# Building the per-channel output-gate broadcast tile by a DRAM round trip in place of tensor-engine broadcasts

A Trainium2 kernel in Tile, reviewed for correctness before it was run.

## The reference

~~~python
import jax, jax.numpy as jnp
from jax import lax
import numpy as np
D_MODEL = 1024
BATCH = 1
SEQ = 256
DEPTH = 2
N_A_LAYERS = DEPTH // 2
N_B_LAYERS = DEPTH - N_A_LAYERS
N_SUBLAYERS = 3
GLA_HEADS = 4
GLA_DK = D_MODEL // 2 // GLA_HEADS
GLA_DV = D_MODEL // GLA_HEADS
GLA_GATE_RANK = 16
GLA_TAU = 16.0
GLA_CHUNK = 64
MLA_HEADS = 8
QK_NOPE = 128
QK_ROPE = 64
V_HEAD = 128
KV_LORA = 256
Q_LORA = 384
ROPE_THETA = 10000.0
Q_BLOCK = 128
D_FF = 2816
EPS = 1e-6
MAX_POS_OFFSET = 1024
kernel_name = 'gla_mla_yoco_hybrid'
def rmsnorm(x, g):
    xf = x.astype(jnp.float32)
    y = xf * lax.rsqrt(jnp.mean(xf * xf, axis=-1, keepdims=True) + EPS)
    return (y * g.astype(jnp.float32)).astype(x.dtype)
def swiglu(h, w_gu, w_down):
    gate, up = jnp.split(h @ w_gu, 2, axis=-1)
    return (jax.nn.silu(gate) * up) @ w_down
def sublayer(x, shift, scale, gate, g_pre, g_post, fn, res_weight):
    h = rmsnorm(x, g_pre) * (1 + scale[:, None, :]) + shift[:, None, :]
    return x + res_weight * gate[:, None, :] * rmsnorm(fn(h), g_post)
def rope_tables(positions):
    inv_freq = ROPE_THETA ** (-jnp.arange(0, QK_ROPE, 2, dtype=jnp.float32) / QK_ROPE)
    ang = positions.astype(jnp.float32)[..., None] * inv_freq
    return jnp.cos(ang), jnp.sin(ang)
def apply_rope(x, cos, sin):
    cos = cos.astype(x.dtype)
    sin = sin.astype(x.dtype)
    x1, x2 = jnp.split(x, 2, axis=-1)
    return jnp.concatenate([x1 * cos - x2 * sin, x1 * sin + x2 * cos], axis=-1)
def gla_chunked(q, k, v, log_a):
    B, S, H, DK = q.shape
    C = GLA_CHUNK
    N = S // C
    f32 = jnp.float32
    def chunks(t):
        return t.astype(f32).reshape(B, N, C, H, t.shape[-1]).transpose(0, 3, 1, 2, 4)
    q, k, v, log_a = chunks(q) * DK ** -0.5, chunks(k), chunks(v), chunks(log_a)
    b = jnp.cumsum(log_a, axis=3)
    b_last = b[:, :, :, -1:, :]
    q_dec = q * jnp.exp(b)
    k_dec = k * jnp.exp(-b)
    causal = jnp.tril(jnp.ones((C, C), dtype=bool))
    att = jnp.where(causal, jnp.einsum('bhnid,bhnjd->bhnij', q_dec, k_dec), 0.0)
    o_intra = jnp.einsum('bhnij,bhnjv->bhniv', att, v)
    upd = jnp.einsum('bhncd,bhncv->bhndv', k * jnp.exp(b_last - b), v)
    decay = jnp.exp(b_last[:, :, :, 0, :])
    def step(state, inp):
        dec, u = inp
        return dec[..., None] * state + u, state
    s0 = jnp.zeros((B, H, DK, v.shape[-1]), f32)
    _, states = lax.scan(step, s0, (jnp.moveaxis(decay, 2, 0), jnp.moveaxis(upd, 2, 0)))
    states = jnp.moveaxis(states, 0, 2)
    o = o_intra + jnp.einsum('bhncd,bhndv->bhncv', q_dec, states)
    return o.transpose(0, 2, 3, 1, 4).reshape(B, S, H, v.shape[-1])
def gla_mixer(h, w_in, w_gate_up, b_gate, g_out, w_out):
    B, S, _ = h.shape
    kd = GLA_HEADS * GLA_DK
    vd = GLA_HEADS * GLA_DV
    q, k, v, g_low, r = jnp.split(h @ w_in, [kd, 2 * kd, 2 * kd + vd, 2 * kd + vd + GLA_GATE_RANK], axis=-1)
    log_a = jax.nn.log_sigmoid((g_low @ w_gate_up + b_gate).astype(jnp.float32)) / GLA_TAU
    o = gla_chunked(q.reshape(B, S, GLA_HEADS, GLA_DK), k.reshape(B, S, GLA_HEADS, GLA_DK),
                    v.reshape(B, S, GLA_HEADS, GLA_DV), log_a.reshape(B, S, GLA_HEADS, GLA_DK))
    o = rmsnorm(o, g_out).astype(h.dtype).reshape(B, S, vd)
    return (o * jax.nn.silu(r)) @ w_out
def mla_shared_kv(h, w_kv_a, g_kv, w_kv_b, cos, sin):
    B, S, _ = h.shape
    c_kv, k_pe = jnp.split(h @ w_kv_a, [KV_LORA], axis=-1)
    c_kv = rmsnorm(c_kv, g_kv)
    k_rope = apply_rope(k_pe, cos, sin)
    kv = (c_kv @ w_kv_b).reshape(B, S, MLA_HEADS, QK_NOPE + V_HEAD)
    k_nope, v = jnp.split(kv, [QK_NOPE], axis=-1)
    return k_nope, k_rope, v
def mla_mixer(h, k_nope, k_rope, v, w_dq, g_q, w_uq, w_out, cos, sin):
    B, S, _ = h.shape
    c_q = rmsnorm(h @ w_dq, g_q)
    q = (c_q @ w_uq).reshape(B, S, MLA_HEADS, QK_NOPE + QK_ROPE)
    q_nope, q_rope = jnp.split(q, [QK_NOPE], axis=-1)
    q_rope = apply_rope(q_rope, cos[:, :, None, :], sin[:, :, None, :])
    scale = (QK_NOPE + QK_ROPE) ** -0.5
    nb = S // Q_BLOCK
    qn_blocks = q_nope.reshape(B, nb, Q_BLOCK, MLA_HEADS, QK_NOPE).transpose(1, 0, 2, 3, 4)
    qr_blocks = q_rope.reshape(B, nb, Q_BLOCK, MLA_HEADS, QK_ROPE).transpose(1, 0, 2, 3, 4)
    key_pos = jnp.arange(S)
    neg = jnp.finfo(jnp.float32).min
    def attend(args):
        qn, qr, blk = args
        s = (jnp.einsum('bqhd,bkhd->bhqk', qn, k_nope) +
             jnp.einsum('bqhr,bkr->bhqk', qr, k_rope)).astype(jnp.float32) * scale
        q_pos = blk * Q_BLOCK + jnp.arange(Q_BLOCK)
        s = jnp.where(key_pos[None, :] <= q_pos[:, None], s, neg)
        p = jax.nn.softmax(s, axis=-1).astype(v.dtype)
        return jnp.einsum('bhqk,bkhv->bqhv', p, v)
    o = lax.map(attend, (qn_blocks, qr_blocks, jnp.arange(nb)))
    o = o.transpose(1, 0, 2, 3, 4).reshape(B, S, MLA_HEADS * V_HEAD)
    return o @ w_out
def setup_inputs(seed: int = 0) -> dict:
    key = jax.random.key(seed)
    ks = jax.random.split(key, 24)
    D = D_MODEL
    f32 = jnp.float32
    def w(k, shape, fan_in):
        return jax.random.normal(k, shape, f32) * fan_in ** -0.5
    def gain(k, shape):
        return 1.0 + 0.1 * jax.random.normal(k, shape, f32)
    def bias(k, shape):
        return 0.01 * jax.random.normal(k, shape, f32)
    gla_in_cols = 2 * GLA_HEADS * GLA_DK + 2 * GLA_HEADS * GLA_DV + GLA_GATE_RANK
    offsets = jax.random.randint(ks[2], (BATCH, 1), 0, MAX_POS_OFFSET, dtype=jnp.int32)
    return {
        'x': jax.random.normal(ks[0], (BATCH, SEQ, D), f32),
        'c': jax.random.normal(ks[1], (BATCH, D), f32),
        'positions': offsets + jnp.arange(SEQ, dtype=jnp.int32)[None, :],
        'cond_w': w(ks[3], (DEPTH, D, 3 * N_SUBLAYERS * D), D),
        'cond_b': bias(ks[4], (DEPTH, 3 * N_SUBLAYERS * D)),
        'norm_g': gain(ks[5], (DEPTH, N_SUBLAYERS, 2, D)),
        'ffn_w_gu': w(ks[6], (DEPTH, 2, D, 2 * D_FF), D),
        'ffn_w_down': w(ks[7], (DEPTH, 2, D_FF, D), D_FF),
        'gla_w_in': w(ks[8], (N_A_LAYERS, D, gla_in_cols), D),
        'gla_w_gate_up': w(ks[9], (N_A_LAYERS, GLA_GATE_RANK, GLA_HEADS * GLA_DK), GLA_GATE_RANK),
        'gla_b_gate': 0.1 * jax.random.normal(ks[10], (N_A_LAYERS, GLA_HEADS * GLA_DK), f32),
        'gla_g_out': gain(ks[11], (N_A_LAYERS, GLA_DV)),
        'gla_w_out': w(ks[12], (N_A_LAYERS, GLA_HEADS * GLA_DV, D), GLA_HEADS * GLA_DV),
        'kv_g_in': gain(ks[13], (D,)),
        'kv_cond_w': w(ks[14], (D, 2 * D), D),
        'kv_cond_b': bias(ks[15], (2 * D,)),
        'mla_w_kv_a': w(ks[16], (D, KV_LORA + QK_ROPE), D),
        'mla_g_kv': gain(ks[17], (KV_LORA,)),
        'mla_w_kv_b': w(ks[18], (KV_LORA, MLA_HEADS * (QK_NOPE + V_HEAD)), KV_LORA),
        'mla_w_dq': w(ks[19], (N_B_LAYERS, D, Q_LORA), D),
        'mla_g_q': gain(ks[20], (N_B_LAYERS, Q_LORA)),
        'mla_w_uq': w(ks[21], (N_B_LAYERS, Q_LORA, MLA_HEADS * (QK_NOPE + QK_ROPE)), Q_LORA),
        'mla_w_out': w(ks[22], (N_B_LAYERS, MLA_HEADS * V_HEAD, D), MLA_HEADS * V_HEAD),
    }
def reference(x, c, positions, cond_w, cond_b, norm_g, ffn_w_gu, ffn_w_down,
              gla_w_in, gla_w_gate_up, gla_b_gate, gla_g_out, gla_w_out,
              kv_g_in, kv_cond_w, kv_cond_b, mla_w_kv_a, mla_g_kv, mla_w_kv_b,
              mla_w_dq, mla_g_q, mla_w_uq, mla_w_out):
    cos, sin = rope_tables(positions)
    c_act = jax.nn.silu(c)
    k_nope = k_rope = v_shared = None
    for layer in range(DEPTH):
        mods = jnp.split(c_act @ cond_w[layer] + cond_b[layer], 3 * N_SUBLAYERS, axis=-1)
        g = norm_g[layer]
        x = sublayer(x, mods[0], mods[1], mods[2], g[0, 0], g[0, 1],
                     lambda h: swiglu(h, ffn_w_gu[layer, 0], ffn_w_down[layer, 0]), 0.5)
        if layer < N_A_LAYERS:
            i = layer
            x = sublayer(x, mods[3], mods[4], mods[5], g[1, 0], g[1, 1],
                         lambda h: gla_mixer(h, gla_w_in[i], gla_w_gate_up[i], gla_b_gate[i],
                                             gla_g_out[i], gla_w_out[i]), 1.0)
        else:
            i = layer - N_A_LAYERS
            x = sublayer(x, mods[3], mods[4], mods[5], g[1, 0], g[1, 1],
                         lambda h: mla_mixer(h, k_nope, k_rope, v_shared, mla_w_dq[i], mla_g_q[i],
                                             mla_w_uq[i], mla_w_out[i], cos, sin), 1.0)
        x = sublayer(x, mods[6], mods[7], mods[8], g[2, 0], g[2, 1],
                     lambda h: swiglu(h, ffn_w_gu[layer, 1], ffn_w_down[layer, 1]), 0.5)
        if layer == N_A_LAYERS - 1:
            kv_shift, kv_scale = jnp.split(c_act @ kv_cond_w + kv_cond_b, 2, axis=-1)
            h_kv = rmsnorm(x, kv_g_in) * (1 + kv_scale[:, None, :]) + kv_shift[:, None, :]
            k_nope, k_rope, v_shared = mla_shared_kv(h_kv, mla_w_kv_a, mla_g_kv, mla_w_kv_b, cos, sin)
    return x
_drawn_inputs = setup_inputs
def setup_inputs(seed=0):
    import zlib
    import numpy as np
    out = dict(_drawn_inputs(seed))
    spreads = {}
    factors = {'kv_cond_b': 8.0, 'mla_g_q': 4.422}
    for name, (base, spread) in spreads.items():
        noise = np.random.default_rng([zlib.crc32(name.encode()), seed]).standard_normal(out[name].shape)
        drawn = base * np.exp(spread * noise) if base else spread * noise
        out[name] = __import__('jax').numpy.asarray(drawn.astype(out[name].dtype))
    for name, factor in factors.items():
        out[name] = (out[name] * factor).astype(out[name].dtype)
    return out
~~~

## The kernel before

This version passed the check below.

Parts that the change does not touch are left out, as marked.

~~~python
from contextlib import ExitStack
import heapq
import numpy as np
import concourse.bass as bass
import concourse.tile as tile
from concourse import mybir
from concourse._compat import with_exitstack
F32 = mybir.dt.float32
F32R = mybir.dt.float32r
BF16 = mybir.dt.bfloat16
U8 = mybir.dt.uint8
I32 = mybir.dt.int32
AF = mybir.ActivationFunctionType
ALU = mybir.AluOpType
AX = mybir.AxisListType
P = 128
D = 1024
KT = D // P
NFF = 11
EPS = 1e-6
NEG = -3.0e38
TAU = 16.0
FFN, GLA, MLA = 0, 1, 2
SUBS = [(0, 0, FFN), (0, 1, GLA), (0, 2, FFN), (1, 0, FFN), (1, 1, MLA), (1, 2, FFN)]
LAGS = [10.2799, 7.2443, 9.4799, 6.9606, 4.9599, -4.7389]
CAPS = [32, 28, 26, 31, 30, 31]
CHAIN = -2.2125
SPLIT = [-2.0349, 10.708, -3.7217, -4.1519, 3.4987, -4.2215]
LOAD = 4.1553
SPANS = [74.4236, 65.0, 142.1562, 97.1863, 50.9282, 86.2791]
COND = 18.33
KV_SHIFT = 12.14
AT_ONCE = -1000.0
PATIENCE = 0.405
NW, NRAW, NCRAW = 34, 4, 4
# ... lines 36 to 38 left out
class Order:
    LATENCY = {
# ... lines 41 to 46 left out
    TABLE = {AF.Exp: 1, AF.Ln: 2, AF.Silu: 3, AF.Sin: 4}
    WRITES = ("out", "accum_out", "ap", "dst")
    def __init__(self, tc):
# ... lines 50 to 52 left out
        self.pos = [0.0, 0.0]
        self.off = None
        self.at = None
        self.shift = 0.0
# ... lines 57 to 62 left out
        self.tags = {}
        self.tile_tag = {}
        self.tile_ops = {}
    def tile(self, pool, shape, dt, name, tag, bufs):
        t = pool.tile(list(shape), dt, name=name, tag=tag, bufs=bufs)
        self.tags[tag] = bufs
        self.tile_tag[t.tensor.name] = tag
        return t
    class Engine:
# ... lines 72 to 77 left out
    @staticmethod
    def region(ap):
        dims = list(ap.ap)
        step = dims[0][0]
        lo = ap.offset % step if step else ap.offset
        hi = lo + sum(s * (n - 1) for s, n in dims[1:] if s > 0) + 1
        p0 = ap.offset // step if step else 0
        if str(ap.space).endswith(bass.MemoryType.PSUM):
            lo, hi = lo // 512 * 512, -(-hi // 512) * 512
        return p0, p0 + dims[0][1], lo, hi
    def cost(self, eng, method, outs, ins, kw):
        o = outs[0]
        n = 1
        for d in o.shape[1:]:
            n *= d
        psum = any(str(i.space).endswith(bass.MemoryType.PSUM) for i in ins)
        if method == "dma_start":
            src = kw["in_"]
# ... lines 96 to 102 left out
        if eng == "scalar":
            ptr = sum(1 for k in ("scale", "bias") if isinstance(kw.get(k), bass.AP))
            return 0.833e-3 * n + (0.05 if psum else 0.092) + 0.093 * ptr + (0.09 if "accum_out" in kw else 0.0)
        if eng == "gpsimd":
            return (0.464 + 0.165 * (n - 1)) if kw.get("op") == ALU.pow else 0.05 + 1e-3 * n
        ptr = 0.06 if any(isinstance(kw.get(k), bass.AP) for k in ("scalar", "scalar1", "scalar2")) \
            and (method == "tensor_scalar" or not psum) and method != "tensor_tensor_reduce" else 0.0
        if method in ("tensor_copy", "tensor_scalar", "memset") and not psum \
                and not str(o.space).endswith(bass.MemoryType.PSUM) and n > 1:
            return 0.521e-3 * n + 0.068 + ptr
        if method == "tensor_reduce":
            n = 1
            for d in ins[0].shape[1:]:
                n *= d
        if psum and method in ("tensor_reduce", "tensor_tensor", "copy_predicated"):
            return 1.042e-3 * n + 0.068
        return 1.042e-3 * n + ptr + (0.125 if psum else 0.068) + (0.07 if method == "tensor_tensor_reduce" else 0.0)
    def note(self, eng, method, args, kw):
        nc = self.nc
        names = {"matmul": ("out", "lhsT", "rhs"), "memset": ("ap", "constant")}.get(method, ("out", "in_"))
        kw = dict(zip(names, args), **kw)
        outs = [v for k, v in kw.items() if k in self.WRITES and isinstance(v, bass.AP)]
        ins = [v for k, v in kw.items() if k not in self.WRITES and isinstance(v, bass.AP)]
        op = Op()
        op.idx = len(self.ops)
        op.eng = "dma" if method == "dma_start" else eng
        op.fn = lambda: getattr(getattr(nc, eng), method)(**kw)
        op.table = self.TABLE.get(kw.get("func")) if eng == "scalar" else None
        op.cost = self.cost(eng, method, outs, ins, kw)
        h = self.h
        if self.at is not None:
            op.key = self.at
        else:
            op.key = self.pos[h] + LAGS[self.sub] * h + self.shift
            if eng == "tensor":
                self.pos[h] += op.cost
        if self.off is not None:
            op.key += self.off
        elif op.eng == "dma":
            op.key += LOAD
        elif eng != "tensor":
            op.key += CHAIN
        op.urgent = self.off is None or self.off == AT_ONCE
        op.cap = self.cap
        op.preds, op.tiles, op.first, op.prev, op.banks = {}, [], [], None, set()
        seen = set()
        for aps, write in ((ins, False), (outs, True)):
            for ap in aps:
                if str(ap.space).endswith(bass.MemoryType.DRAM):
                    continue
                name = ap.tensor.name
                r = self.region(ap)
                if eng != "tensor" and str(ap.space).endswith(bass.MemoryType.PSUM):
                    op.banks.update((name, b) for b in range(r[2], r[3], 512))
                hist = self.hist.setdefault(name, [])
                keep = []
                for e in hist:
                    (q, qr, qw) = e
                    if qr[0] < r[1] and r[0] < qr[1] and qr[2] < r[3] and r[2] < qr[3] and q is not op:
                        if write or qw:
                            op.preds[q.idx] = q
                        if write and r[0] <= qr[0] and qr[1] <= r[1] and r[2] <= qr[2] and qr[3] <= r[3]:
                            continue
                    keep.append(e)
                keep.append((op, r, write))
                self.hist[name] = keep
                if name in self.tile_tag and name not in seen:
                    seen.add(name)
                    if name not in self.tile_ops:
                        self.tile_ops[name] = 0
                        op.first.append(name)
                    self.tile_ops[name] += 1
                    op.tiles.append(name)
        if self.along is not None:
            self.tile_ops[self.along] = 0
            op.first.append(self.along)
        if method == "memset" and outs[0].tensor.name in self.tile_tag and self.ops:
            q = self.ops[-1]
            op.preds[q.idx] = q
        if self.queue is not None:
            q = self.last.get(self.queue)
            if q is not None:
                op.preds.setdefault(q.idx, q)
                op.prev = q
            self.last[self.queue] = op
        op.succ = []
        for q in op.preds.values():
            q.succ.append(op)
        op.left = len(op.preds)
        op.ready = 0.0
        self.ops.append(op)
    @staticmethod
    def latency(a, b):
        if b.eng == "dma":
            return 1.25
        return Order.LATENCY[a.eng].get(b.eng, 0.2)
    def issue(self):
# ... lines 200 to 213 left out
        while True:
            best = None
            for e in engines:
# ... lines 217 to 220 left out
                else:
                    continue
                if best is None or t < best[0]:
                    best = (t, e)
# ... lines 225 to 227 left out
            while pending[e] and pending[e][0][0] <= t + 1e-9:
                _, k, i, op = heapq.heappop(pending[e])
                heapq.heappush(avail[e], (k, i, op))
            if not avail[e]:
                continue
            free[e] = t
            k, i, op = heapq.heappop(avail[e])
            blocked = None
            need = {}
            for n in op.first:
                tag = self.tile_tag[n]
                need[tag] = need.get(tag, 0) + 1
            for tag, c in need.items():
                s = slots[tag]
                c += max(0, self.tags[tag] - op.cap) if op.cap is not None and tag == "w" else 0
                if len(s) < c:
                    blocked = (tag, None)
# ... lines 245 to 248 left out
            if blocked:
                if blocked[1] is None:
                    wait[blocked[0]].append(op)
                else:
                    heapq.heappush(pending[e], (blocked[1], k, i, op))
                continue
            after = 0.0
            for b in op.banks:
                q = bank.get(b)
                if q is not None and q.eng != e:
                    after = max(after, q.end + self.latency(q, op))
            if after > t + 1e-9:
                heapq.heappush(pending[e], (after, k, i, op))
                continue
            if op.cost > 0.5 and not op.urgent:
                soon = [p for p in pending[e] if p[3].urgent and p[0] <= t + PATIENCE]
                if soon:
                    heapq.heappush(avail[e], (k, i, op))
                    r, k, i, op = min(soon, key=lambda p: p[0])
                    free[e] = r
                    continue
            for n in op.first:
                slots[self.tile_tag[n]].pop(0)
            if op.table is not None and op.table != table:
                table, t = op.table, t + 1.28
            op.start, op.end = t, t + op.cost
# ... lines 275 to 278 left out
            for n in op.tiles:
                left[n] -= 1
                tag = self.tile_tag[n]
                first = 1.25 if tag in ("raw", "craw") else 0.27
                last[n] = max(last[n], op.end + (2.0 if e == "dma" else first))
                if left[n] == 0:
                    tag = self.tile_tag[n]
                    slots[tag].append(last[n])
                    slots[tag].sort()
# ... lines 288 to 295 left out
        if len(order) != len(self.ops):
            stuck = {t: len(w) for t, w in wait.items() if w}
            raise RuntimeError(f"no order: {len(order)} of {len(self.ops)} issued, waiting {stuck} at {t:.1f}")
        order.sort(key=lambda o: (o.start, o.idx))
        place = {o.idx: i for i, o in enumerate(order)}
        assert all(place[i] < place[o.idx] for o in order for i in o.preds)
        self.end = max(o.end for o in order)
        prev = {}
        for op in order:
            ins = op.fn().ins
            for tag in {self.tile_tag[n] for n in op.first}:
                if tag in prev and prev[tag].engine != ins.engine:
                    self.tc.add_manual_dep(
                        ins, prev[tag].name,
                        mybir.DependencyInfo(mybir.DependencyClass.NoSync, mybir.DependencyReason.DATA),
                        reason="tiles of one tag are given out in this order")
                prev[tag] = ins
class Pair:
    def __init__(self, banks):
        self.banks = banks
    def __getitem__(self, at):
        rows, cols = at
        n = cols.start // 512
        return self.banks[n][rows, cols.start - 512 * n:cols.stop - 512 * n]
def _cody_waite():
    two_pi = 2.0 * np.pi
    parts, rest = [], two_pi
    for _ in range(3):
        m, e = np.frexp(rest)
        part = np.ldexp(np.floor(m * 256.0) / 256.0, e)
        parts.append(float(np.float32(part)))
        rest -= part
    parts.append(float(np.float32(rest)))
    return parts
@with_exitstack
def trunk_kernel(ctx: ExitStack, tc: tile.TileContext, a: dict, out: bass.AP):
    order = Order(tc)
    class nc:
        vector, scalar, tensor = order.engine("vector"), order.engine("scalar"), order.engine("tensor")
        gpsimd, sync = order.engine("gpsimd"), order.engine("sync")
    PSUM = bass.MemoryType.PSUM
    const = ctx.enter_context(tc.tile_pool(name="const", bufs=1))
    pool = ctx.enter_context(tc.tile_pool(name="pool", bufs=1))
    small = ctx.enter_context(tc.tile_pool(name="small", bufs=8))
    psum = ctx.enter_context(tc.tile_pool(name="psum", bufs=2, space=PSUM))
    def wtile(name, dt=F32, shape=(P, 1024)):
        return order.tile(pool, shape, dt, name, "w", NW)
    def raw_tile(tag="raw", bufs=NRAW):
        return order.tile(pool, [P, 1024], F32, tag, tag, bufs)
    def yt():
        return Pair([order.tile(psum, [P, 512], F32, "y", f"y{order.h}", 2) for _ in range(2)])
    def ut():
        return order.tile(psum, [P, 512], F32, "u", f"u{order.h}", 1)
    def tt():
        return order.tile(psum, [P, 512], F32, "t", f"t{order.h}", 1)
    def st(n=8, name="st"):
        return order.tile(small, [P, n], F32, name, f"s{n}", 12)
    warm = const.tile([P, 8], F32, name="warm")
    nc.vector.memset(warm, 0.0)
    nc.scalar.activation(out=warm, in_=warm, func=AF.Silu)
    order.at = -2000.0
    x_sb = [const.tile([P, D], F32, name=f"x{h}") for h in range(2)]
    cact = const.tile([P, D], F32, name="cact")
    nc.sync.dma_start(out=x_sb[0], in_=a["x"][0])
    nc.sync.dma_start(out=cact, in_=a["c"].to_broadcast([P, D]))
    order.at = None
    nc.scalar.activation(out=cact, in_=cact, func=AF.Silu)
    order.at = -2000.0
    NCOL = a["cols"].shape[1]
    cols = const.tile([P, NCOL], F32, name="cols")
    for o, n in ((0, 24), (144, 16)):
        nc.sync.dma_start(out=cols[:, o:o + n], in_=a["cols"][:, o:o + n])
    order.at = -900.0
    for o, n in ((24, 120), (160, NCOL - 160)):
        nc.sync.dma_start(out=cols[:, o:o + n], in_=a["cols"][:, o:o + n])
    order.at = None
    for o in [72 * l + 24 * b + 8 for l in range(2) for b in range(3)] + [248]:
        nc.vector.tensor_scalar(out=cols[:, o:o + 8], in0=cols[:, o:o + 8], scalar1=1.0, scalar2=None, op0=ALU.add)
    C_CB, C_NG, C_KB, C_KG, C_GO, C_GQ, C_GKV = 0, 144, 240, 256, 264, 266, 269
    ident = const.tile([P, P], F32, name="ident")
    nc.gpsimd.memset(ident, 1.0)
    nc.gpsimd.affine_select(out=ident, in_=ident, pattern=[[-1, P]], compare_op=ALU.is_equal,
                            fill=0.0, base=0, channel_multiplier=1)
    junks = [const.tile([P, D], BF16, name=f"junk{i}") for i in range(2)]
    mhalf = const.tile([P, 8], F32, name="mhalf")
    nc.gpsimd.memset(mhalf, -0.5)
    L = {}
    def late_constants():
        tril = L["tril"] = const.tile([P, P], F32, name="tril")
        after = L["after"] = const.tile([P, P], F32, name="after")
        ind = L["ind"] = const.tile([P, 2], F32, name="ind")
# ... lines 387 to 397 left out
        keep = L["keep"] = const.tile([P, 4, P], U8, name="keep")
        for h in range(4):
            nc.vector.tensor_copy(out=keep[:, h, :], in_=tril)
        causal = L["causal"] = const.tile([P, P], F32, name="causal")
# ... lines 402 to 404 left out
        wgate = L["wgate"] = const.tile([17, 512], F32, name="wgate")
        nc.sync.dma_start(out=wgate, in_=a["gate_w"])
    cos_sb, sin_sb = [], []
    def rope_tables():
        invf = const.tile([P, 32], F32, name="invf")
        nc.sync.dma_start(out=invf, in_=a["inv_freq"].to_broadcast([P, 32]))
        c1, c2, c3, c4 = _cody_waite()
        magic = 12582912.0
        big = 4096.0
        for h in range(2):
            pi = st(1, "posi").bitcast(I32)
            nc.sync.dma_start(out=pi, in_=a["pos"][h])
            pf = st(1, "posf")
            nc.vector.tensor_copy(out=pf, in_=pi)
            r = const.tile([P, 32], F32, name=f"rot{h}")
            nc.vector.tensor_scalar(out=r, in0=invf, scalar1=pf, scalar2=None, op0=ALU.mult)
            k = const.tile([P, 32], F32, name=f"rotk{h}")
# ... lines 422 to 430 left out
            sn = const.tile([P, 32], F32, name=f"sin{h}")
            cs = const.tile([P, 32], F32, name=f"cos{h}")
# ... lines 433 to 440 left out
    def split(src, width, name):
        hi = wtile(f"{name}h", F32R, (P, width))
        lo = wtile(f"{name}l", F32R, (P, width))
        order.off, order.cap = SPLIT[order.sub], CAPS[order.sub]
        order.along, order.queue = lo.tensor.name, "split"
        nc.scalar.copy(out=hi, in_=src)
        order.along = order.queue = None
        nc.vector.tensor_tensor(out=lo, in0=src, in1=hi, op=ALU.subtract)
        order.off = order.cap = None
        return hi, lo
    def weights(key, src, widths):
        if key not in cache:
            got = []
            for t, w in enumerate(widths):
                raw = raw_tile()
                order.queue = "load"
                nc.sync.dma_start(out=raw[:, :w], in_=src[t])
                order.queue = None
                got.append(split(raw[:, :w], w, "w"))
# ... lines 460 to 465 left out
    mods = {}
    ready = {}
    def cond_pair(key, src, dests, first=None):
        if key not in mods:
            mods[key] = const.tile([P, 16 if key == "kv" else 24], F32, name=f"mods_{key}")
        for t, (dc, bc) in enumerate(dests):
            v = raw_tile("craw", NCRAW)
            was = order.at
            if first is not None:
                order.at = first + t
            nc.sync.dma_start(out=v, in_=src[t])
            order.at = was
            nc.vector.tensor_tensor_reduce(out=v, in0=v, in1=cact, scale=1.0, scalar=cols[:, bc:bc + 1],
                                           op0=ALU.mult, op1=ALU.add, accum_out=mods[key][:, dc:dc + 1])
    def times_gain(key, j, n, g):
        m = mods[key][:, 8 + j:8 + j + n]
        nc.vector.tensor_tensor(out=m, in0=m, in1=cols[:, g + j:g + j + n], op=ALU.mult)
    def cond_ss(s):
        layer, sub, _ = SUBS[s]
        o = C_CB + layer * 72 + sub * 24
        g = C_NG + (layer * 3 + sub) * 16
        for j in range(8):
            yield lambda j=j: cond_pair(s, a["cond"][layer, sub * 12 + j], [(j, o + j), (8 + j, o + 8 + j)])
        def fin():
            times_gain(s, 0, 8, g)
            ready[("ss", s)] = (mods[s][:, 8:16], mods[s][:, 0:8])
        yield fin
    def cond_kv():
        for j in range(8):
            yield lambda j=j: cond_pair("kv", a["kv_cond"][j], [(j, C_KB + j), (8 + j, C_KB + 8 + j)])
        def fin():
            times_gain("kv", 0, 8, C_KG)
            ready["kv"] = (mods["kv"][:, 8:16], mods["kv"][:, 0:8])
        yield fin
    def cond_gate(s):
        layer, sub, kind = SUBS[s]
        o = C_CB + layer * 72 + sub * 24 + 16
        for j in range(4):
            yield lambda j=j: cond_pair(s, a["cond"][layer, sub * 12 + 8 + j],
                                        [(16 + 2 * j, o + 2 * j), (17 + 2 * j, o + 2 * j + 1)])
        def fin():
            m = mods[s][:, 16:24]
            g = C_NG + (layer * 3 + sub) * 16 + 8
            nc.vector.scalar_tensor_tensor(out=m, in0=m, scalar=0.5 if kind == FFN else 1.0,
                                           in1=cols[:, g:g + 8], op0=ALU.mult, op1=ALU.mult)
            gp = wtile("gp")
            for b in range(2):
                t = tt()
                for i in range(4):
                    c = 4 * b + i
                    nc.tensor.transpose(out=t[:, i * P:(i + 1) * P],
                                        in_=m[:, c:c + 1].broadcast_to([P, P]), identity=ident)
                was, order.off = order.off, AT_ONCE
                nc.scalar.copy(out=gp[:, b * 512:(b + 1) * 512], in_=t)
                order.off = was
            ready[("gp", s)] = gp
        yield fin
    def conditioning(tasks, span):
        start = order.pos[0]
        for i, task in enumerate(tasks):
            order.at, order.off = start + span * i / len(tasks), COND
            order.task = (start, i / len(tasks))
            task()
        order.task = None
        order.at = order.off = None
    def rstd(dst, ss, n=1):
        v = st(n, "var")
        nc.vector.tensor_scalar(out=v, in0=ss, scalar1=EPS, scalar2=None, op0=ALU.add)
        nc.gpsimd.tensor_tensor(out=dst, in0=v, in1=mhalf[:, :n], op=ALU.pow)
    def x_rstd(x):
        s2 = st(2, "ss2")
        for n in range(2):
            c = slice(n * 512, (n + 1) * 512)
            nc.scalar.activation(out=junks[order.h][:, c], in_=x[:, c], func=AF.Square, scale=1.0 / 32.0,
                                 accum_out=s2[:, n:n + 1])
        v = st(1, "var")
        nc.vector.tensor_scalar(out=v, in0=s2[:, 0:1], scalar1=s2[:, 1:2], scalar2=EPS, op0=ALU.add, op1=ALU.add)
        r = st(1, "rs")
        nc.gpsimd.tensor_tensor(out=r, in0=v, in1=mhalf[:, :1], op=ALU.pow)
        return r
    def post(h, y, gp, dst=None):
        x = x_sb[h]
        r = x_rstd(y)
        z = wtile("z")
        for n in range(2):
            c = slice(n * 512, (n + 1) * 512)
            nc.vector.tensor_tensor(out=z[:, c], in0=y[:, c], in1=gp[:, c], op=ALU.mult)
        for n in range(2):
            c = slice(n * 512, (n + 1) * 512)
            nc.vector.scalar_tensor_tensor(out=x[:, c], in0=z[:, c], scalar=r, in1=x[:, c],
                                           op0=ALU.mult, op1=ALU.add)
            if dst is not None:
                nc.sync.dma_start(out=dst[:, c], in_=x[:, c])
    HL = 2
    XS = 2
    HI = [0, 1]
    def to_hilo(src32, hi, lo, act=False):
        if act:
            nc.scalar.copy(out=hi, in_=src32)
        else:
            nc.vector.tensor_copy(out=hi, in_=src32)
        nc.vector.tensor_tensor(out=lo, in0=src32, in1=hi, op=ALU.subtract)
    def pre(h, mod, keep=False):
# ... lines 569 to 578 left out
        for b in range(2):
            t = tt() if b == 0 else ut()
            for i in range(4):
                c = 4 * b + i
                nc.tensor.transpose(out=t[:, i * P:(i + 1) * P], in_=xs[:, c * P:(c + 1) * P], identity=ident)
            for i in range(4):
                c = 4 * b + i
# ... lines 586 to 592 left out
            if keep:
                (nc.scalar.copy if b == 0 else nc.vector.tensor_copy)(
                    out=xn[:, 4 * b:4 * b + 4, :], in_=t.rearrange("p (i k) -> p i k", i=4))
            for i in range(0, 4, HL):
# ... lines 597 to 599 left out
    def transposed(src, n, hi, lo, gain=None):
        for b in range((n + 3) // 4):
            cs = range(4 * b, min(4 * b + 4, n))
            t = tt()
            for i, c in enumerate(cs):
                nc.tensor.transpose(out=t[:, i * P:(i + 1) * P], in_=src[:, c * P:(c + 1) * P], identity=ident)
            if gain is None:
                w = len(cs) * P
                nc.scalar.copy(out=hi[:, 4 * b:4 * b + len(cs), :], in_=t[:, :w])
                nc.vector.tensor_tensor(out=lo[:, 4 * b:4 * b + len(cs), :], in0=t[:, :w],
                                        in1=hi[:, 4 * b:4 * b + len(cs), :], op=ALU.subtract)
# ... lines 611 to 626 left out
    NS = 4
# ... lines 628 to 634 left out
    def start():
# ... lines 636 to 638 left out
        def normed(h):
# ... lines 640 to 645 left out
            for b in range(2):
                t = tt() if b == 0 else ut()
                for i in range(4):
                    c = 4 * b + i
                    nc.tensor.transpose(out=t[:, i * P:(i + 1) * P], in_=xs[:, c * P:(c + 1) * P], identity=ident)
                nc.scalar.copy(out=xT[b][:, :, h, :], in_=t.rearrange("p (i k) -> p i k", i=4))
            order.h = 0
        hi = [wtile("hhi", F32R, both) for _ in range(2)]
# ... lines 654 to 658 left out
        for k in range(KT):
# ... lines 660 to 662 left out
            for p in range(2):
                raw = raw_tile()
                order.queue = "load"
                order.at = -1000.0 + 10 * k + 4 + p
                nc.sync.dma_start(out=raw, in_=a["w_start"][k, p])
                order.at = order.queue = None
                w.append(split(raw, 1024, "w"))
            if k == 0:
                order.at = -994.5
                nc.sync.dma_start(out=x_sb[1], in_=a["x"][1])
                order.at = None
                for h in range(2):
                    normed(h)
                for h in range(2):
                    order.h = h
                    y = yt()
                    us.append([ut(), tt(), y.banks[0], y.banks[1]])
                order.h = 0
                order.pos[1] = order.pos[0]
# ... lines 682 to 703 left out
    def gated(u, sg=None):
        if sg is None:
            sg = order.tile(pool, [P, 256], F32, "sg", "sg", 3)
# ... lines 707 to 709 left out
    def ffn(h, s, hh):
# ... lines 711 to 714 left out
        def down(j, sg):
            ghi = order.tile(pool, [P, 2, P], F32R, "ghi", "ghi", 2)
            glo = order.tile(pool, [P, 2, P], F32R, "glo", "glo", 2)
# ... lines 718 to 743 left out
    def gla(h, s, hh):
# ... lines 745 to 760 left out
        gl = order.tile(small, [P, 17], F32, "gl", "gl", 2)
        nc.gpsimd.memset(gl[:, 16:17], 1.0)
        nc.vector.tensor_copy(out=gl[:, 0:16], in_=u[:, 0:16])
        nc.scalar.copy(out=v[:, 0:256], in_=u[:, 16:272])
        u = column(1, [[4, 4]], 256)
        nc.scalar.copy(out=v[:, 256:512], in_=u[:, 0:256])
        t = tt()
        nc.tensor.transpose(out=t[0:17, 0:P], in_=gl, identity=ident)
        glT = order.tile(small, [17, P], F32, "glT", "glT", 2)
        nc.vector.tensor_copy(out=glT, in_=t[0:17, 0:P])
        z = tt()
        nc.tensor.matmul(z, glT, L["wgate"], start=True, stop=True)
        u = column(2, K512, 512)
        nc.scalar.copy(out=v[:, 512:1024], in_=u)
        la2 = wtile("la")
        la, az = la2[:, 0:512], la2[:, 512:1024]
# ... lines 777 to 782 left out
        eb, enb = ekq[:, 0:512], ekq[:, 512:1024]
        b_ps = tt()
        nc.tensor.matmul(b_ps, L["tril"], la, start=True, stop=True)
        nc.scalar.activation(out=eb, in_=b_ps, func=AF.Exp)
        nc.scalar.activation(out=enb, in_=b_ps, func=AF.Exp, scale=-1.0)
        d_ps = tt()
        nc.tensor.matmul(d_ps, L["after"], la, start=True, stop=True)
        ekt = wtile("ekt")
        ku = ekt[:, 0:512]
        nc.scalar.activation(out=ku, in_=d_ps, func=AF.Exp)
        dec_ps = tt()
        for hd in range(4):
            nc.tensor.matmul(dec_ps[:, 2 * hd:2 * hd + 2], la[:, hd * P:(hd + 1) * P], L["ind"], start=True, stop=True)
# ... lines 796 to 803 left out
        for b, src in enumerate((eb, enb)):
            t = tt()
            for hd in range(4):
                nc.tensor.transpose(out=t[:, hd * P:(hd + 1) * P], in_=src[:, hd * P:(hd + 1) * P], identity=ident)
            nc.scalar.copy(out=qkT[:, 4 * b:4 * b + 4, :], in_=t)
        sr = wtile("sr")
        for i in range(2):
            u = column(5 + i, K512, 512)
            nc.scalar.activation(out=sr[:, i * 512:(i + 1) * 512], in_=u, func=AF.Silu)
            if i == 0:
                at = tt()
                for hd in range(4):
                    nc.tensor.matmul(at[:, hd * P:(hd + 1) * P], qkT[:, 4 + hd, :], qkT[:, hd, :],
# ... lines 817 to 820 left out
        def update(ch):
# ... lines 822 to 824 left out
            for hp in range(2):
                up = tt()
                for e in range(2):
                    hd = 2 * hp + e
                    nc.tensor.matmul(up[:, e * 256:(e + 1) * 256], ku[rows, hd * P:(hd + 1) * P],
                                     v[rows, hd * 256:(hd + 1) * 256], start=True, stop=True)
                if n == 0:
                    nc.scalar.copy(out=new[:, 2 * hp:2 * hp + 2, :], in_=up)
                else:
                    for e in range(2):
# ... lines 835 to 844 left out
        for hd in range(4):
            nc.tensor.matmul(o[:, hd * 256:(hd + 1) * 256], am[:, hd * P:(hd + 1) * P], v[:, hd * 256:(hd + 1) * 256],
                             start=True, stop=False, skip_group_check=True)
            for ch in range(2):
                n = 2 * h + ch
                if n == 0:
                    continue
                nc.tensor.matmul(o[64 * ch:64 * ch + 64, hd * 256:(hd + 1) * 256], qkT[:, hd, 64 * ch:64 * ch + 64], states[n][:, hd, :],
                                 start=False, stop=(ch == 1), skip_group_check=True)
# ... lines 854 to 869 left out
    def rope(dst, src, cs, sn, nh):
        cb = cs.rearrange("p (o d) -> p o d", o=1).broadcast_to([P, nh, 32])
        sb = sn.rearrange("p (o d) -> p o d", o=1).broadcast_to([P, nh, 32])
        t = wtile("rt", F32, (P, 2, nh, 32))
        x1, x2 = src[:, :, 0:32], src[:, :, 32:64]
# ... lines 875 to 880 left out
    def mla_kv(h, xn):
# ... lines 882 to 893 left out
        kvs["krT", h] = const.tile([P, 2, P], F32, name=f"krT{h}")
# ... lines 895 to 906 left out
        ckv = kp[:, 0:256]
        nc.scalar.copy(out=kp[:, 0:320], in_=u[:, 0:320])
        nc.scalar.activation(out=junks[order.h][:, 0:256], in_=ckv, func=AF.Square, scale=1.0 / 16.0, accum_out=s1)
        r = st(1, "rskv")
# ... lines 911 to 918 left out
        transposed(ckv, 2, chi, clo, gain=lambda c: cols[:, C_GKV + c:C_GKV + c + 1])
        t = tt()
        for e in range(2):
            nc.tensor.transpose(out=t[:, e * P:(e + 1) * P], in_=kp[:, 384 + e * P:384 + (e + 1) * P], identity=ident)
        nc.scalar.copy(out=kvs["krT", h], in_=t[:, 0:2 * P].rearrange("p (e k) -> p e k", e=2))
        kn = wtile("kn")
        for n in range(4):
# ... lines 926 to 932 left out
            dst = kn if n < 2 else kvs["v", h]
            nc.scalar.copy(out=dst[:, (n % 2) * 512:(n % 2 + 1) * 512], in_=u)
        for b in range(2):
            t = tt()
            for i in range(4):
                hd = 4 * b + i
                nc.tensor.transpose(out=t[:, i * P:(i + 1) * P], in_=kn[:, hd * P:(hd + 1) * P], identity=ident)
            nc.scalar.copy(out=kvs["kT", h][:, 4 * b:4 * b + 4, :],
                           in_=t.rearrange("p (i k) -> p i k", i=4))
    def mla(h, s, hh):
# ... lines 943 to 954 left out
        cq = wtile("cq", F32, (P, 384))
        nc.scalar.copy(out=cq, in_=u[:, 0:384])
        nc.scalar.activation(out=junks[order.h][:, 0:384], in_=cq, func=AF.Square, accum_out=s1)
        v1 = st(1, "msq")
# ... lines 959 to 972 left out
        for n in range(2):
            c = slice(n * 512, (n + 1) * 512)
            nc.scalar.copy(out=qn[:, c], in_=qn_ps[:, c])
        u = ut()
        ws = weights(("uqr",), a["uq_r"], [1024, 512])
# ... lines 978 to 981 left out
        qr = wtile("qr", F32, (P, 2, 512))
        nc.scalar.copy(out=qr[:, 0, :], in_=u)
        rope(qr[:, 1, :].rearrange("p (h d) -> p h d", h=8), qr[:, 0, :].rearrange("p (h d) -> p h d", h=8),
             cos_sb[h], sin_sb[h], 8)
        qT = wtile("qT", F32, (P, 8, P))
        qrT = wtile("qrT", F32, (P, 4, P))
        for b in range(2):
            t = tt()
            for i in range(4):
                nc.tensor.transpose(out=t[:, i * P:(i + 1) * P], in_=qn[:, (4 * b + i) * P:(4 * b + i + 1) * P],
                                    identity=ident)
            nc.scalar.copy(out=qT[:, 4 * b:4 * b + 4, :], in_=t)
        t = tt()
        for i in range(4):
            nc.tensor.transpose(out=t[:, i * P:(i + 1) * P], in_=qr[:, 1, i * P:(i + 1) * P], identity=ident)
        nc.scalar.copy(out=qrT, in_=t)
        ohi, olo = wtile("ahi", F32R, (P, 8, P)), wtile("alo", F32R, (P, 8, P))
        nb = h + 1
        for g in range(2):
            pr = wtile("pr", F32, (P, 4, nk))
            for gg in range(nb):
# ... lines 1003 to 1012 left out
                nc.vector.tensor_tensor(out=sv[:, :, nk - P:nk], in0=sv[:, :, nk - P:nk],
                                        in1=L["causal"].rearrange("p (o k) -> p o k", o=1).broadcast_to([P, per, P]),
                                        op=ALU.add)
                mx = st(4, "mx")
# ... lines 1017 to 1027 left out
            for kb in range(nb):
                t = tt()
                for i in range(4):
                    nc.tensor.transpose(out=t[:, i * P:(i + 1) * P], in_=pr[:, i, kb * P:(kb + 1) * P], identity=ident)
                nc.scalar.copy(out=pT[:, kb], in_=t)
            o = tt()
            for i in range(4):
                hd = 4 * g + i
                for kb in range(nb):
                    nc.tensor.matmul(o[:, i * P:(i + 1) * P], kvs["v", kb][:, hd * P:(hd + 1) * P], pT[:, kb, i, :],
                                     start=(kb == 0), stop=(kb == nb - 1))
            nc.scalar.copy(out=ohi[:, 4 * g:4 * g + 4, :], in_=o)
            nc.vector.tensor_tensor(out=olo[:, 4 * g:4 * g + 4, :], in0=o, in1=ohi[:, 4 * g:4 * g + 4, :],
                                    op=ALU.subtract)
# ... lines 1042 to 1044 left out
    def half(h):
        order.h = h
        for s, (layer, sub, kind) in enumerate(SUBS):
# ... lines 1048 to 1069 left out
            y = {FFN: ffn, GLA: gla, MLA: mla}[kind](h, s, hh)
            post(h, y, ready[("gp", s)], out[h] if s == len(SUBS) - 1 else None)
    begin = start()
    half(0)
# ... lines 1074 to 1085 left out
def _layout(i):
    L = {}
# ... lines 1088 to 1131 left out
def kernel(**inputs):
    import concourse.bacc as bacc
    from concourse.bass_utils import run_bass_kernel_spmd
    L = _layout({k: np.asarray(v) for k, v in inputs.items()})
    nc = bacc.Bacc("TRN2", target_bir_lowering=False, num_devices=1)
    arrays, a = {}, {}
    for name, v in L.items():
        arrays[f"in_{name}"] = v
        a[name] = nc.dram_tensor(f"in_{name}", v.shape, mybir.dt.from_np(v.dtype), kind="ExternalInput").ap()
    out = nc.dram_tensor("out", (2, P, D), F32, kind="ExternalOutput").ap()
# ... lines 1142 to 1151 left out
~~~

## The change

Each sublayer needs its gate vector (1024 values, held as eight columns over 128 partitions) repeated on all partitions as `gp`. The old code made it with eight broadcast transposes and two wide PSUM evacuations. The new code transposes the eight columns once into an `[8, 128]` row tile, writes that to a small DRAM tile, and reads it back with a partition-broadcast DMA, which takes work off the tensor and scalar engines. The `Order` list scheduler learns to follow DRAM tiles, so that the read-back is placed after the write.

~~~diff
--- before.py
+++ after.py
@@ -147,12 +147,15 @@
         op.preds, op.tiles, op.first, op.prev, op.banks = {}, [], [], None, set()
         seen = set()
         for aps, write in ((ins, False), (outs, True)):
             for ap in aps:
+                name = ap.tensor.name
                 if str(ap.space).endswith(bass.MemoryType.DRAM):
-                    continue
-                name = ap.tensor.name
-                r = self.region(ap)
+                    if name not in self.tile_tag:
+                        continue
+                    r = (0, 1, 0, 1)
+                else:
+                    r = self.region(ap)
                 if eng != "tensor" and str(ap.space).endswith(bass.MemoryType.PSUM):
                     op.banks.update((name, b) for b in range(r[2], r[3], 512))
                 hist = self.hist.setdefault(name, [])
                 keep = []
@@ -337,8 +340,9 @@
     const = ctx.enter_context(tc.tile_pool(name="const", bufs=1))
     pool = ctx.enter_context(tc.tile_pool(name="pool", bufs=1))
     small = ctx.enter_context(tc.tile_pool(name="small", bufs=8))
     psum = ctx.enter_context(tc.tile_pool(name="psum", bufs=2, space=PSUM))
+    dram = ctx.enter_context(tc.tile_pool(name="dram", bufs=1, space=bass.MemoryType.DRAM))
     def wtile(name, dt=F32, shape=(P, 1024)):
         return order.tile(pool, shape, dt, name, "w", NW)
     def raw_tile(tag="raw", bufs=NRAW):
         return order.tile(pool, [P, 1024], F32, tag, tag, bufs)
@@ -507,18 +511,18 @@
             m = mods[s][:, 16:24]
             g = C_NG + (layer * 3 + sub) * 16 + 8
             nc.vector.scalar_tensor_tensor(out=m, in0=m, scalar=0.5 if kind == FFN else 1.0,
                                            in1=cols[:, g:g + 8], op0=ALU.mult, op1=ALU.mult)
+            t = tt()
+            nc.tensor.transpose(out=t[0:8, 0:P], in_=m, identity=ident)
+            row = order.tile(small, [8, P], F32, "row", "row", 2)
+            was, order.off = order.off, AT_ONCE
+            nc.scalar.copy(out=row, in_=t[0:8, 0:P])
+            order.off = was
+            gd = order.tile(dram, [8, P], F32, "gd", f"gd{s}", 1)
+            nc.sync.dma_start(out=gd, in_=row)
             gp = wtile("gp")
-            for b in range(2):
-                t = tt()
-                for i in range(4):
-                    c = 4 * b + i
-                    nc.tensor.transpose(out=t[:, i * P:(i + 1) * P],
-                                        in_=m[:, c:c + 1].broadcast_to([P, P]), identity=ident)
-                was, order.off = order.off, AT_ONCE
-                nc.scalar.copy(out=gp[:, b * 512:(b + 1) * 512], in_=t)
-                order.off = was
+            nc.sync.dma_start(out=gp, in_=gd.rearrange("c f -> (c f)").rearrange("(o n) -> o n", o=1).to_broadcast([P, D]))
             ready[("gp", s)] = gp
         yield fin
     def conditioning(tasks, span):
         start = order.pos[0]
~~~

## The check

The check is the build for the chip, then a run in the instruction-level simulator with its race detector on. The run must end, and the outputs must be finite and agree with the reference within bounds. The ways it can end:

A. it passes
B. a data race: two accesses to the same memory (SBUF, PSUM or DRAM) that nothing orders, a PSUM bank conflict among them
C. a semaphore race: a wait that different increments can meet, or an increment or clear that is not ordered with a wait and can change what the wait sees
D. deadlock or hang: instructions wait on each other for ever, whether the build finds the cycle, the simulator stops, or the run times out
E. NaN or inf turns up in an output or on the way
F. wrong values: finite, but they differ from the reference by more than the check allows
G. a read of memory that was never written or still holds another tile's data, or an access out of bounds
H. the build refuses the kernel: no space, an operand or instruction that the hardware rules do not allow, or a check of the builder such as low-precision accumulation
I. the chip stops the program with an error

## The review, before the run

**Layout.** The old path gave `gp[p, 128c + j] = m[j, c]`. The new transpose has `in_=m` of `[128, 8]` and writes `t[0:8, 0:P]`, so `t[c, j] = m[j, c]`. `row` and `gd` keep that, and `"c f -> (c f)"` puts `m[j, c]` at offset `128c + j`. `to_broadcast([P, D])` then repeats the 1024 values on every partition. Same values and order. The transpose form matches the existing `in_=gl` into `t[0:17, 0:P]`.

**Initialisation.** The copy reads exactly the written part of `t`. `row`, `gd` and `gp` are each written whole before being read. Nothing unwritten is touched.

**DRAM read after write.** Two DMAs on the same queue are not ordered by the hardware; the Trainium skill's "DMA: Bandwidth & Descriptors" requires the second to wait on the first's completion semaphore.
- `gd` is a pool tile, so Tile tracks the write and the read and emits that wait.
- In `Order.note`, the old `continue` for every DRAM operand would have hidden this edge. Now only names outside `self.tile_tag` are skipped, and both accesses get `r = (0, 1, 0, 1)`. They overlap, so the write becomes a predecessor of the read.
- Kernel inputs and `out` are not in `tile_tag` and are still skipped.
- This appears to be the first DMA-to-DMA dependence in the visible code, so it relies on Tile rather than on an exercised path.

**Reuse.** Each sublayer has its own tag `gd{s}`, and no DRAM tile is recycled. `row` has two slots and its release follows the DMA that reads it. `gp` is read by `post` on the vector engine and released by Tile as before.

**PSUM.** One `tt()` is used instead of two, with tag `t{h}` and one slot. The evacuating copy still runs at `AT_ONCE`, so the bank is freed promptly. The eight banks (four `y`, two `u`, two `t`) are unchanged.

**Slot order and deadlock.** The first writer of `gp`, a tile of tag `w`, is now a sync-queue DMA instead of a scalar copy.
- `issue` still chains first writers of one tag across engines with a NoSync edge. A DMA's `.ins` is already taken this way for `raw`.
- `Order` emits one total order in which predecessors and slot-freeing operations come first. The sync queue therefore cannot block on something behind it.
- `gp` loses its -1000 key and now competes at `COND`. It carries no cap, while splits must leave `34 - cap` slots (2 to 8), so weight prefetch alone cannot starve it. A "no order" error is possible but unlikely.

**Scheduler bookkeeping.** `latency` returns 1.25 for any DMA successor. `cost` already handles an SBUF source (the output store) and a broadcast source (`a["c"]`). The gap of 0.27 assumed before a `w` slot is reused affects only the estimate.

**Space.** This deserves the least trust. `row` adds 2 × 512 B = 1 KiB per partition.
- `pool` takes 34 × 4 + 16 + 16 + 3 + 4 = 175 KiB.
- The visible `const` tiles take about 25.4 KiB.
- `small` takes about 3.7 KiB, `row` included.

That is about 204 KiB of the roughly 208 KiB usable that the skill's "SBUF — State Buffer" gives. About 4 KiB remains, less whatever the omitted lines allocate. If `NW = 34` is the largest that fits, the slack is under 4 KiB but probably still above 1 KiB.

**Numerics.** Each value still passes through one fp32 transpose and one scalar copy. The two DMAs do not cast.

**Smaller points.** DMA shapes agree (`[8,128]` to `[8,128]`, `[128,1024]` to `[128,1024]`). The merge in `rearrange` needs a contiguous DRAM tile, which a plain `[8, P]` allocation should be.

Chances: A 0.77, B 0.04, C 0.01, D 0.05, E 0.01, F 0.02, G 0.02, H 0.07, I 0.01.

Forecast: A.

## The result

The version passed the check. It also gave the right result on a Trainium2 chip.

## Which parts matter

Each of these was run through the same check:

- the change without its part at lines 151 to 154 (from `if str(ap.space).endswith(bass.MemoryType.DRAM):`) of the kernel before: was refused by the build ("RuntimeError: no order: 3884 of 6858 issued, waiting {'w': 4, 'raw': 1, 'u1': 2} at 562.6 /   line 1149, in kernel: trunk_kernel(tc, a, out) /   line 1076, in trunk_kernel: order.issue()")
- the change without its part at lines 511 to 520 (from `gp = wtile("gp")`) of the kernel before: passed the check

## Why

The risky place is the chain copy to `row`, DMA to `gd`, DMA to `gp`. Three things must hold.

**The host order puts the read after the write.** `Order.note` builds predecessors from a per-tensor history. `gd` is made by `order.tile(dram, [8, P], F32, "gd", f"gd{s}", 1)`, so its name is in `self.tile_tag` and the test `if name not in self.tile_tag: continue` lets it through. Write and read both get `r = (0, 1, 0, 1)`, which overlaps itself, so the write lands in `op.preds` of the read. Kernel inputs and `out` are not in `tile_tag` and are still skipped. `issue` then checks `assert all(place[i] < place[o.idx] for o in order for i in o.preds)`.

The runs bear this out. With the old `continue` kept, the build stopped with "no order: 3884 of 6858 issued, waiting {'w': 4, 'raw': 1, 'u1': 2} at 562.6". The code gives a likely reason. The read of `gd` then has no predecessor, yet it is the first writer of `gp` and takes a `w` slot when it is issued. The modelled DMA engine could issue it whenever its loads were blocked, long before `m` was ready, and the slot would stay taken until `post` had used `gp`. Up to six such tiles could come out of 34, while each `split` must also leave `34 - cap` slots free. The message names `w` first among the waits, but it does not print which tiles held the slots.

Had an order been found there, no edge in `Order` would have required the read to come after the write in the emitted code. Not run.

**The machine waits between the two DMAs.** `gd` is a pool tile, so Tile sees a write and then a read of it and makes the second DMA wait for the first. The race detector was on and the check passed. The same holds for the scalar copy into `row` before the DMA out, and for the DMA into `gp` before `post` reads `gp[:, c]`.

**The values keep their places.** The transpose gives `t[c, j] = m[j, c]`. `row` and `gd` are `[8, P]`. The flattened read puts that value at offset `128c + j` and repeats it on every partition, as the eight broadcast transposes did. The correct result in the simulator and on the chip agrees.

A slot cycle between `gp` and the weight splits was the other danger, because the first writer of `gp` is now a DMA with key `at + COND` and no longer a scalar copy with `AT_ONCE`. With the edge in place an order exists. The `add_manual_dep` edges then hold the first writers of tag `w` to that order across engines.

Making `gd` with `dram.tile` directly would leave it out of `tile_tag` and bring back the hidden edge. Not run.

The run without the new `gp` code passed. So the tracking lines and the `dram` pool do no harm by themselves, though no DRAM tile is made in that run, and the new `gp` code is what needs the tracking.

The evidence does not settle how much SBUF or how many `w` slots are left over, nor whether the round trip is faster.

## On a chip

The version also gave the right result on a Trainium2 chip, so that question is answered for the run made. The Trainium skill's "DMA: Bandwidth & Descriptors" says that two DMAs on one queue are not ordered by the queue, so later runs rest on the completion wait between the write and the read of `gd`. Nothing shown gives the time of the round trip on a chip.

## The review in hindsight

The forecast was right. The deciding step was "the old `continue` for every DRAM operand would have hidden this edge", followed by the check that both accesses get the same region, so that the write becomes a predecessor of the read. The run without those lines confirms that the new `gp` code depends on them.

One real weakness is where the review put its least trust. It named SBUF space, which turned out to suffice, while the one run that failed, with the tracking left out, failed over slots, with tag `w` among the waits. The review did write that a "no order" error was "possible but unlikely", but it supported this only by saying that weight prefetch could not starve `gp`.

It did not ask the reverse question, whether an early `gp` could starve the splits. The code shows it: `slots[self.tile_tag[n]].pop(0)` runs at the first write, and the first writer of `gp` is now a DMA whose only predecessor is the write of `gd`; its key sets a preference and does not hold it back when other DMAs are blocked. Joining that to the edge already found would have tied the correctness argument and the deadlock argument to the same lines.

## What to carry to other kernels

When a kernel has its own scheduler and data starts to pass through a new memory space, check that the scheduler's dependence tracking covers that space, besides the framework's own. A lost edge need not first appear as stale data: here the build without the tracking failed with no order over slots. When the first writer of a pooled tile moves to another engine, check what still holds that write back, because the slot is taken there.
